# A change to a kernel

A Trainium2 kernel in raw Bass. Each change is traced through the code before it is run; then its result is given, and at the end why.

## The inputs

From the reference program:

~~~python
D_MODEL = 1024
BATCH = 1
SEQ = 512
DEPTH = 1
DEC_BATCH = 8
DEC_SEQ = 8
PAST_LEN = 2048
PAGE_SIZE = 128
A_GROUPS = ((128, 1), (512, 4), (2048, 16))
A_N_GROUPS = 3
A_HEADS = 8
A_HEAD_DIM = 64
A_WIDTH = A_HEADS * A_HEAD_DIM
A_STEPS = 128
A_BLOCK = 128
B_CHUNK = 128
B_GROUPS = 8
B_WIDTH = D_MODEL
B_GROUP_DIM = B_WIDTH // B_GROUPS
MOE_GROUPS = 4
MOE_EXPERTS_PER_GROUP = 4
MOE_EXPERTS = MOE_GROUPS * MOE_EXPERTS_PER_GROUP
MOE_TOP_K = 2
MOE_HIDDEN = 512
EPS = 1e-6
IN_COLS = 3 * A_N_GROUPS * A_WIDTH + 2 * B_WIDTH + 2 * D_MODEL
kernel_name = 'hybrid_dilated_attn_sgu_hmoe_step'
_drawn_inputs = setup_inputs
def setup_inputs(seed: int = 0) -> dict:
    key = jax.random.key(seed)
    ks = iter(jax.random.split(key, 40))
    def nrm(shape, scale):
        return jax.random.normal(next(ks), shape, jnp.float32) * scale
    L, D = DEPTH, D_MODEL
    x_prompt = nrm((BATCH, SEQ, D), 1.0)
    x_sample = nrm((DEC_BATCH, DEC_SEQ, D), 1.0)
    cache_kv_w128 = nrm((L, DEC_BATCH, min(A_GROUPS[0][0], PAST_LEN), 2, A_HEADS, A_HEAD_DIM), 1.0)
    cache_kv_w512 = nrm((L, DEC_BATCH, min(A_GROUPS[1][0], PAST_LEN), 2, A_HEADS, A_HEAD_DIM), 1.0)
    cache_kv_w2048 = nrm((L, DEC_BATCH, min(A_GROUPS[2][0], PAST_LEN), 2, A_HEADS, A_HEAD_DIM), 1.0)
    c_prompt = nrm((BATCH, D), 1.0)
    c_sample = nrm((DEC_BATCH, D), 1.0)
    return {
        'x_prompt': x_prompt,
        'x_sample': x_sample,
        'cache_kv_w128': cache_kv_w128,
        'cache_kv_w512': cache_kv_w512,
        'cache_kv_w2048': cache_kv_w2048,
        'c_prompt': c_prompt,
        'c_sample': c_sample,
        'w_ada': nrm((L, D, 6 * D), 0.5 * D ** -0.5),
        'b_ada': nrm((L, 6 * D), 0.02),
        'norm1_g': 1.0 + nrm((L, D), 0.05),
        'norm2_g': 1.0 + nrm((L, D), 0.05),
        'w_in': nrm((L, D, IN_COLS), D ** -0.5),
        'sgu_ln_g': 1.0 + nrm((L, B_WIDTH), 0.05),
        'sgu_ln_b': nrm((L, B_WIDTH), 0.02),
        'sgu_w': jnp.tril(nrm((L, B_GROUPS, B_CHUNK, B_CHUNK), B_CHUNK ** -0.5)),
        'sgu_b': 1.0 + nrm((L, B_GROUPS, B_CHUNK), 0.1),
        'w_pa': nrm((L, A_WIDTH, D), A_WIDTH ** -0.5),
        'w_pb': nrm((L, B_WIDTH, D), B_WIDTH ** -0.5),
        'w_o': nrm((L, D, D), D ** -0.5),
        'w_route_group': nrm((L, D, MOE_GROUPS), D ** -0.5),
        'b_route_group': nrm((L, MOE_GROUPS), 0.01),
        'w_route_expert': nrm((L, MOE_GROUPS, D, MOE_EXPERTS_PER_GROUP), D ** -0.5),
        'b_route_expert': nrm((L, MOE_GROUPS, MOE_EXPERTS_PER_GROUP), 0.01),
        'w_gate': nrm((L, MOE_EXPERTS, D, MOE_HIDDEN), D ** -0.5),
        'w_up': nrm((L, MOE_EXPERTS, D, MOE_HIDDEN), D ** -0.5),
        'w_down': nrm((L, MOE_EXPERTS, MOE_HIDDEN, D), MOE_HIDDEN ** -0.5),
        'normf_g': 1.0 + nrm((D,), 0.05),
        'w_ada_final': nrm((D, 2 * D), 0.5 * D ** -0.5),
        'b_ada_final': nrm((2 * D,), 0.02),
    }
def setup_inputs(seed=0):
    import zlib
    import numpy as np
    out = dict(_drawn_inputs(seed))
    spreads = {}
    factors = {'cache_kv_w128': 5.943,
     'cache_kv_w512': 2.905,
     'norm2_g': 3.394,
     'sgu_ln_b': 2.753,
     'sgu_b': 4.274,
     'b_route_group': 8.0,
     'b_route_expert': 8.0,
     'cache_kv_w2048': 4.329}
    for name, (base, spread) in spreads.items():
        noise = np.random.default_rng([zlib.crc32(name.encode()), seed]).standard_normal(out[name].shape)
        drawn = base * np.exp(spread * noise) if base else spread * noise
        out[name] = __import__('jax').numpy.asarray(drawn.astype(out[name].dtype))
    for name, factor in factors.items():
        out[name] = (out[name] * factor).astype(out[name].dtype)
    return out
~~~

## The kernel

This version passes the check below. Parts that the changes do not touch are left out, as marked.

~~~python
from contextlib import ExitStack
import numpy as np
import concourse.bass as bass
from concourse import mybir
F32 = mybir.dt.float32
F32R = mybir.dt.float32r
U32 = mybir.dt.uint32
ALU = mybir.AluOpType
ACT = mybir.ActivationFunctionType
AX = mybir.AxisListType
P = 128
D = 1024
KD = D // P
SEQ, NB, NT = 512, 8, 8
NS = NB * NT
TILES = 5
ROWS = [P] * 4 + [NS]
TOK = SEQ + NS
H, DH = 8, 64
# ... lines 20 to 23 left out
CH = 512
# ... lines 25 to 30 left out
SLOT = 4096
HALF = SLOT // 2
# ... lines 33 to 35 left out
KEYS = STEPS + NT
KT_SLOTS = 10
QUADS = ((0, 1), (1, 5), (5, 9), (9, 13))
WORK = 14936
# ... lines 40 to 44 left out
    at = 0
# ... lines 46 to 115 left out
def copy_keys(tp, KT, kTs, wait_keys_read):
    def copy(eng, unit, b, x):
# ... lines 118 to 128 left out
        if tp.users[u] == "act":
            unit.activation(dst[:, :, 0:STEPS], src, ACT.Copy).then_inc(tp.done(u), 1)
# ... lines 131 to 133 left out
class Ring:
# ... lines 135 to 137 left out
        self.users, self.first = [], {}
        self.turn, self.at, self.before = list(range(len(banks))), [], []
    def stage(self, name, uses, user):
        self.first[name] = len(self.users)
        self.users += [user] * uses
        for _ in range(uses):
            b = self.turn.pop(0)
            self.turn.append(b)
            earlier = [m for m, used in enumerate(self.at) if used == b]
            self.before.append(earlier[-1] if earlier else None)
            self.at.append(b)
    def rotate(self, turn):
        self.turn = list(turn)
    def bank(self, m):
        return self.banks[self.at[m]]
    def wait_empty(self, pe, m):
        if self.before[m] is not None:
            self.wait_emptied(pe, self.before[m])
    def wait_emptied(self, eng, m):
        user = self.users[m]
        eng.wait_ge(self.emptied[user], self.users[:m + 1].count(user))
    def wait_filled(self, eng, m):
        eng.wait_ge(self.filled, m + 1)
    def done(self, m):
        return self.emptied[self.users[m]]
def build(nc, t, out):
    ctx = ExitStack()
    with ctx:
        def sem(name):
            return ctx.enter_context(nc.semaphore(name))
# ... lines 168 to 172 left out
        WK0 = MIX0 + TILES * D
        KEPT0 = WK0 + WORK
        STAT0 = KEPT0 + 768 * 2 + 1536 + 2304
        base = -(-nc.sbuf_base // 32) * 32
        arena = ctx.enter_context(nc.sbuf_tensor("arena", [P, STAT0 + 672], F32))
        cst = ctx.enter_context(nc.sbuf_tensor("cst", [P, CONST_W], F32))
        kept, stat = arena[:, KEPT0:STAT0], arena[:, STAT0:STAT0 + 672]
        psum = ctx.enter_context(nc.psum_tensor("psum", [P, 8, CH], F32))
# ... lines 181 to 191 left out
        def at(start, *shape):
            return shaped(arena[:, start:start + int(np.prod(shape))], shape)
# ... lines 194 to 199 left out
        def parts(start, lo_start, *shape):
            return part(start, *shape), part(lo_start, *shape)
        def slot(n):
            return at((n % SLOTS) * SLOT, SLOT)
        def half_slot(n):
            first = (n % SLOTS) * SLOT
            return at(first, 4, CH), *parts(first + HALF, first, 4, CH)
        hT, hT_lo = parts(HT0, HT0 + KD * TOK, KD, TOK)
        h4_raw = at(HT0, KD, TOK)[:, :, SEQ:TOK]
        h4, h4_lo = parts(KEPT0, KEPT0 + KD * NS, KD, NS)
        mix = at(MIX0, TILES, D)
        mixc = at(MIX0, KD, SEQ)
        qTs = kept[:, 0:768].rearrange("p (g j n) -> p g j n", g=3, j=4)
        kTs = kept[:, 768:1536].rearrange("p (g j n) -> p g j n", g=3, j=4)
        vs = kept[:, 1536:3072].rearrange("p (g n) -> p g n", g=3)
        oT = kept[:, 3072:5376].rearrange("p (j n) -> p j n", j=4)
        mod = at(WK0, 3, 2, D)
        gain_rows, gainT = at(WK0 + 4096, P)[0:KD, :], at(WK0 + 4096 + P, KD)
        modT = at(WK0 + 4096 + P + KD, 2, KD, 9)
# ... lines 219 to 228 stand in the diff
        modbias = at(MIX0 + 2048, CH)
        junk1 = at(MIX0 + 3072, D)
        qn4 = at(MIX0 + 4 * CH, CH)
        kn = at(MIX0 + 2560, TILES, CH)
        vn = at(MIX0 + 5120, 4, CH)
        qT = at(MIX0 + 7168, 4, SEQ)
        kT = at(MIX0 + 9216, 4, SEQ)
        scs = [at(MIX0, H, 2 * P), at(MIX0 + 11264, H, 2 * P)]
        pT = at(MIX0 + 13312, 2, H, P)
        abias = at(MIX0 + 15360, 2, H, P)
        oe = at(MIX0 + 17408, 3, OW)
        cT, row_a = at(KEPT0 + 4608, KD, 32), at(KEPT0 + 4864, CH)
# ... lines 241 to 250 left out
        gain = at(WK0 + 6144, D)
        sga = at(WK0 + 7168, TILES, D)
        sgac = at(WK0 + 7168, KD, SEQ)
# ... lines 254 to 299 left out
        ahead = [at(WK0 + 12288, 4, CH), at(TAIL0 + 2 * D, 4, CH)]
# ... lines 301 to 304 left out
        LAST_BANKS = ((0, 1), (2, 3), (4, 7), (5, 6), (0, 1))
# ... lines 306 to 309 left out
        sgubT, sgubTs = stat[:, 640:648], stat[:, 648:656]
# ... lines 311 to 318 left out
        mm_filled, mm_act, mm_dve = sem("mm_filled"), sem("mm_act"), sem("mm_dve")
        tp_filled, tp_act, tp_dve = sem("tp_filled"), sem("tp_act"), sem("tp_dve")
        act_step, dve_step, pool_step = sem("act_step"), sem("dve_step"), sem("pool_step")
# ... lines 322 to 337 left out
        sgu_in, ln_in, lnvar, lnsqrt, vn_done, vout = (sem(n) for n in (
            "sgu_in", "ln_in", "lnvar", "lnsqrt", "vn_done", "vout"))
# ... lines 340 to 354 left out
        x2_done, y_zero, y_zeroed, spread_done, y_gathered, y_gated = (sem(n) for n in (
            "x2_done", "y_zero", "y_zeroed", "spread_done", "y_gathered", "y_gated"))
        pool_turn = sem("pool_turn")
        x1_in, x1_done, h2_done, rt_in, rt_exp_in, rt_exp, mask_done, rows_done, zero_out, tok_out = (
            sem(n) for n in ("x1_in", "x1_done", "h2_done", "rt_in", "rt_exp_in", "rt_exp", "mask_done", "rows_done",
# ... lines 360 to 365 stand in the diff
        lgT_filled, lgT_out, before_done = sem("lgT_filled"), sem("lgT_out"), sem("before_done")
        hot_done, hot_filled, slot_ready = sem("hot_done"), sem("hot_filled"), sem("slot_ready")
        kv_out, abias_in, scored, exped, oin_in, lse_dif, lse_exp, oc_done = (
            sem(n) for n in ("kv_out", "abias_in", "scored", "exped",
                             "oin_in", "lse_dif", "lse_exp", "oc_done"))
        mm = Ring([psum[:, b, :] for b in range(5)], mm_filled, mm_act, mm_dve)
        ada_bank = psum[:, 5, :]
        tp = Ring([psum[:, b, :] for b in (6, 7, 5)], tp_filled, tp_act, tp_dve)
        tp.rotate((0, 1))
        tp.stage("c", 2, "dve")
        tp.stage("h", 2 * TILES, "act")
        tp.stage("mod", 1, "dve")
        mm.stage("v", 2 * TILES, "act")
# ... lines 379 to 387 stand in the diff
        for g in range(3):
            if g == 0:
                mm.stage("q0", TILES, "act")
            mm.stage(f"k{g}", TILES, "dve")
            mm.stage(f"w{g}", TILES, "act")
            tp.stage(f"qk{g}", 1 + TILES, "act")
            for i in range(6):
                if i < 4:
                    mm.stage(f"s{g}{i}", 2 * len(GT[4 * g + i][2]), "dve")
                if i == 5 and g < 2:
                    mm.stage(f"q{g + 1}", TILES, "act")
                if i >= 2:
                    tp.stage(f"p{g}{i - 2}", 2 * len(GT[4 * g + i - 2][2]), "act")
                    mm.stage(f"o{g}{i - 2}", 1, "dve")
# ... lines 402 to 404 left out
        for b in range(NB + 2):
            if b < NB:
                for x in range(XT):
                    if b and x == PT_AT:
                        tp.stage(f"pt{b - 1}", 1, "dve")
                    tp.stage(f"kt{b}x{x}", 1, KT_USER[x])
                mm.stage(f"ss{b}", 1, "dve")
# ... lines 412 to 435 left out
        yd = dram("yd", (2 * TOK + CAP, D))
        slots_d = dram("slots_d", (E_ALL * EROWS + CAP, 3), U32)
        oscr = [dram(f"oscr{g}", (SEQ, OW)) for g in range(3)]
# ... lines 439 to 453 left out
        def put_chunks(name, last, w, js, between=None):
            for j, pair_ in zip(js, last):
                for m, h in zip(pair_, halves(w, j)):
                    put(name, [m], h)
                    split[-1] = True
                    if between is not None:
                        put_ada(between, 1)
# ... lines 461 to 467 stand in the diff
            return mm.first[name] + TILES * j + tile_order(name, j).index(i)
        def projected(name, n=1):
            return [(bank_of(name, j, 0), mm.first[name] + TILES * j + TILES - 1) for j in range(n)]
        def quarters(m):
            return [(mm.bank(m)[64 * q:64 * q + NS, 256 * q:256 * q + 256], slice(256 * q, 256 * q + 256)) for q in range(2)]
        def put_ada(G, count):
            w, _, col = ada[G]
            for _ in range(count):
                k = len(S0.get(f"ada{G}", []))
                put(f"ada{G}", [("ada", KD * G + k)],
                    w[k * P:(k + 1) * P, col * ADA_COLS:(col + 1) * ADA_COLS].unsqueeze(1))
# ... lines 479 to 481 left out
        put_chunks("gb", projected("gb", 2), w_in, [QKV // CH + 6 + j for j in range(2)])
        put_chunks("pb", projected("pb", 2), t["w_pb"][0], range(2))
        for g in range(3):
            for j, x in enumerate("qkw"):
                put_chunks(f"{x}{g}", projected(f"{x}{g}"), w_in, [3 * j + g], between=g + 1)
# ... lines 487 to 528 left out
        def wait_slot_read(eng, n):
# ... lines 530 to 532 left out
            else:
                eng.wait_ge(mm_filled, last + 1)
# ... lines 535 to 541 left out
        def wait_keys_read(eng, n):
            b, x = divmod(n, XT)
            quad = [x < x1_ for _, x1_ in QUADS].index(True)
            if quad == 3:
                eng.wait_ge(mm_filled, mm.first[f"ss{b}"] + 1)
            else:
                eng.wait_ge(kt_read, 3 * b + quad + 1)
        def store_rows(eng, G):
            eng.wait_ge(ada_out, G + 1)
            for j in range(4):
                r, at_ = 4 * (G - 1) + j, 32 * j
                cols = slice((r % 6) * CH, (r % 6 + 1) * CH)
                eng.dma_start(modp[r // 6:r // 6 + 1, cols], row_a[at_:at_ + 1, :]).then_inc(row_out, 16)
                eng.dma_start(mods[r // 6].rearrange("(b t) n -> b t n", t=NT)[:, :, cols],
                              row_a[at_ + 1:at_ + 9, :].unsqueeze(1).to_broadcast([NB, NT, CH])).then_inc(row_out, 16)
        def load_modulation(eng, norm):
            eng.wait_ge(row_out, 32 * (8, 12)[norm])
            for v, which in enumerate((2, 0, 1)):
                cols = slice(v * D, (v + 1) * D)
                eng.dma_start(mod[:, which, 0, :], modp[norm:norm + 1, cols].partition_broadcast(P)).then_inc(mod_in[norm], 16)
                eng.dma_start(mod[0:NS, which, 1, :], mods[norm, :, cols]).then_inc(mod_in[norm], 16)
        @block.sync
        def _(sp):
            sp.dma_start(x0[:, 0:4, :], t["x_prompt"][0].rearrange("(i p) d -> p i d", p=P)).then_inc(x_in, 16)
            sp.dma_start(x0[0:NS, 4, :], t["x_sample"].rearrange("b t d -> (b t) d")).then_inc(x_in, 16)
# ... lines 567 to 578 left out
            def load(w, e, at_, h):
# ... lines 580 to 582 left out
                sp.dma_start(expert_half(at_ + h)[0], src).then_inc(half_in[at_ + h], 16)
# ... lines 584 to 587 left out
            sp.wait_ge(mm_filled, mm.first["wo"] + 2 * TILES)
            for h in range(2):
                load(t["w_down"][0], 0, 4, h)
            sp.wait_ge(mm_filled, mm.first["lgT"] + TILES - 1)
# ... lines 592 to 597 left out
            sp.dma_start(ahead[0], gate1[:, 0:4, :]).then_inc(ahead_in[0], 16)
            sp.wait_ge(h2_out, 16 * TILES)
            sp.dma_start(ahead[1], gate1[:, 4:8, :]).then_inc(ahead_in[1], 16)
# ... lines 601 to 621 left out
        def _(pool):
# ... lines 623 to 647 left out
            pool.dma_start(sguw, t["sgu_w"][0].rearrange("g t s -> t g s")).then_inc(sgu_in, 16)
            pool.dma_start(stat[0:H, 384:512], t["sgu_b"][0]).then_inc(sgu_in, 16)
            pool.dma_start(lng, t["sgu_ln_g"].partition_broadcast(P)).then_inc(ln_in, 16)
            pool.dma_start(lnb, t["sgu_ln_b"].partition_broadcast(P)).then_inc(ln_in, 16)
            def add_shift(i, x, shift, scaled, done):
                n = ROWS[i]
                pool.wait_ge(scaled, i + 1)
                nc.gpsimd.tensor_tensor(x[0:n, :], x[0:n, :], shift[0:n, :], ALU.add).then_inc(done, 1)
            mm.wait_filled(pool, mm.first["v"])
            nc.gpsimd.memset(zeros, 0.0).then_inc(y_zero, 1)
# ... lines 658 to 663 stand in the diff
            pool.dma_start(out["sgu_v"], mix[0:NS, 4, :]).then_inc(vout, 16)
            for i in range(TILES):
                mm.wait_emptied(pool, bank_of("pb", 1, i))
                if i < 4:
                    pool.dma_start(mixd[:, i::4, :], mixc[:, i::4, :]).then_inc(mix_out, 16)
                else:
                    pool.dma_start(mixd4, mix[0:NS, 4, :]).then_inc(mix_out, 16)
            for g in range(3):
                if g == 0:
                    pool.wait_ge(mm_filled, mm.first["pb"] + 10)
                row_biases(g + 1)
                for kind in ((0, 1), (2,), (3,))[g]:
                    if kind < 2:
                        if kind == 0:
                            pool.wait_ge(mm_filled, mm.first["pb"] + 10)
# ... lines 679 to 693 left out
                for i in range(4):
                    if g == 2 and i == 3:
                        pool.wait_ge(mm_filled, mm.first["s23"] + 2)
# ... lines 697 to 705 left out
            for b in range(NB):
                if b >= 2:
                    pool.wait_ge(mm_filled, mm.first[f"so{b - 2}"] + 1)
# ... lines 709 to 711 left out
            pool.wait_ge(mm_filled, mm.first[f"ss{NB - 1}"] + 1)
            pool.dma_start(gain, t["norm2_g"].partition_broadcast(P)).then_inc(gain_in, 16)
# ... lines 714 to 719 left out
            pool.dma_start(brt[:, 0:4], t["b_route_group"].partition_broadcast(P)).then_inc(rt_in, 16)
            pool.dma_start(brt[:, 4:20], t["b_route_expert"].rearrange("a g e -> a (g e)").partition_broadcast(P)).then_inc(rt_in, 16)
# ... lines 722 to 726 left out
            pool.dma_start(mix[0:NS, 4, :], mixd4).then_inc(mix_back, 16)
# ... lines 728 to 735 left out
            pool.dma_start(gain, t["normf_g"].rearrange("(a n) -> a n", a=1).partition_broadcast(P)).then_inc(gain_in, 16)
            pool.wait_ge(h2_out, 16 * TILES)
            for e in range(3):
# ... lines 739 to 741 left out
                pool.indirect_dma_start(xg[:, e % 2, :], None, h2d, bass.IndirectOffsetOnAxis(
                    ap=slot_hot[:, e:e + 1], axis=0), bounds_check=TOK - 1, oob_is_err=False).then_inc(xg_in[e % 2], 16)
# ... lines 744 to 749 left out
            for par in range(2):
                pool.dma_start(yd[2 * TOK + par:2 * TOK + par + 1, :], h2d[par:par + 1, :]).then_inc(y_out[par], 16)
            pool.wait_ge(tok_out, 16 * 2 * TILES)
            pool.wait_ge(y_zeroed, 16 * (2 * TOK // P))
# ... lines 754 to 756 left out
            def fetch(pair_, par, turned, loads):
                row = ((pair_ % PAIRS) * 2 + par) * EROWS + (pair_ // PAIRS) * CAP
                pool.wait_ge(x_filled, turned)
# ... lines 760 to 762 left out
                pool.indirect_dma_start(xg[:, par, :], None, h2d, bass.IndirectOffsetOnAxis(
                    ap=slot_u[:, par, 0:1], axis=0), bounds_check=TOK - 1, oob_is_err=False).then_inc(xg_in[par], 16)
# ... lines 765 to 795 left out
        def _(pe):
# ... lines 797 to 799 left out
            def transposes(first, u, n, pieces):
                tp.wait_empty(pe, first + u)
                bank = tp.bank(first + u)
                for k, a in enumerate(pieces):
                    ins = nc.tensor.transpose(bank[0:a.shape[-1], k * n:k * n + a.shape[0]], a,
                                              c_("ident", a.shape[0])[:, 0:a.shape[0]])
                ins.then_inc(tp_filled, 1)
# ... lines 807 to 825 left out
            def project(name, lhs, j, g=0, ada_from=None, ahead=(None, None), at_=(1, 1), between=None):
                for half in range(2):
                    tiles = range(4) if paired(name, j) else range(TILES)
                    for i in tiles:
                        if i == at_[half] and ahead[half] is not None:
                            samples_product(*ahead[half], 1 - half)
                        half_product(name, lhs, j, g, half, i)
                        if between is not None:
                            between(half, i)
                    if ada_from is not None:
                        ada_step(g + 1, ada_from + half)
            def samples_product(name, j, lhs, half):
# ... lines 838 to 843 left out
                for k in range(4):
                    for out_, cols in quarters(m):
                        ins = nc.tensor.matmul(out_, lhs[:, 4 * half + k, :], raw[:, k, cols],
                                               start=(half == 0 and k == 0), stop=(half == 1 and k == 3))
                ins.then_inc(samples_read if half == 0 else mm_filled, 1)
            def half_product(name, lhs, j, g, half, i):
                n = S0[name][2 * j + half]
                half_wait(n)
                _, w_hi, w_lo = half_slot(n)
                m = bank_of(name, j, i)
                if half == 0:
                    mm.wait_empty(pe, m)
# ... lines 856 to 862 stand in the diff
                        tally(mm_filled)
                    return
                for k in range(4):
                    if name == "wo":
                        hi, lo = (x[:, k, i * P:(i + 1) * P] for x in mixP[half]) if i < 4 else (x[:, 4 * half + k, :] for x in mix4)
                    else:
                        hi, lo = (perm(x[:, 4 * half + k, :], g, i) for x in lhs) if i < 4 else (
                            h4[:, 4 * half + k, :], h4_lo[:, 4 * half + k, :])
                    three_passes(mm.bank(m)[0:ROWS[i], :], hi, lo, w_hi[:, k, :], w_lo[:, k, :],
                                 half == 0 and k == 0, half == 1 and k == 3)
                if half == 1:
                    tally(mm_filled)
# ... lines 875 to 896 left out
            H_PARTS = (hT, hT_lo)
            def first_rows(n):
# ... lines 899 to 902 left out
                for k in range(4):
                    pe.wait_ge(h_lo, k + 1)
                    for i in range(4):
                        rows = slice(i * P, (i + 1) * P)
# ... lines 907 to 910 left out
            half_product("v", H_PARTS, 0, 0, 0, 4)
            pe.wait_ge(h_lo, KD)
            for i in range(TILES):
                if i == 4:
                    samples_product("v", 1, h4_raw, 0)
                half_product("v", H_PARTS, 0, 0, 1, i)
            project("v", H_PARTS, 1, ahead=(("v", 1, h4_raw), ("u", 0, h4_raw)))
            pe.wait_ge(sgu_in, 32)
            for half in range(2):
                transposes(tp.first["sgu"], half, P, [sguw[:, 4 * half + k, :] for k in range(4)])
            transposes(tp.first["sgu"], 2, H, [stat[0:H, 384:512]])
            tp.wait_emptied(pe, tp.first["sgu"] + 2)
            m = tp.first["rep"]
            tp.wait_empty(pe, m)
            nc.tensor.matmul(tp.bank(m)[0:NS, 0:NS], c_("rep", NT), sguT[0:NT, :, 0:NT], start=True, stop=True)
            nc.tensor.matmul(tp.bank(m)[0:NS, NS:NS + H], c_("rep", NT), sgubT[0:NT, :],
                             start=True, stop=True).then_inc(tp_filled, 1)
# ... lines 928 to 962 stand in the diff
                        m = mm.first[f"s{g}{i}"] + 2 * kk + par
                        mm.wait_empty(pe, m)
                        for j in range(4):
                            ins = nc.tensor.matmul(mm.bank(m)[:, j * P:(j + 1) * P],
# ... lines 967 to 969 left out
                        ins.then_inc(mm_filled, 1)
            def tile_values(g, i, keys):
# ... lines 972 to 981 left out
                for hp in range(H):
# ... lines 983 to 988 left out
                ins.then_inc(mm_filled, 1)
# ... lines 990 to 992 left out
            for g in range(3):
# ... lines 994 to 1015 left out
                if g < 2:
                    project(f"q{g + 1}", H_PARTS, 0, g=g + 1, ada_from=0, ahead=ahead_of(f"q{g + 1}", f"k{g + 1}"),
                            at_=(1, 3))
# ... lines 1019 to 1036 left out
            def quad_scores(b, quad):
# ... lines 1038 to 1040 left out
                cols = slice(g * KEYS, (g + 1) * KEYS)
# ... lines 1042 to 1052 left out
                ins.then_inc(mm_filled if quad == 3 else kt_read, 1)
# ... lines 1054 to 1065 left out
            def attend(b):
# ... lines 1067 to 1084 left out
                ins.then_inc(mm_filled, 1)
# ... lines 1086 to 1119 left out
            for c in range(2):
# ... lines 1121 to 1129 left out
                for i in range(TILES):
# ... lines 1131 to 1140 left out
                    ins.then_inc(mm_filled, 1)
# ... lines 1142 to 1147 left out
            for i in range(TILES):
# ... lines 1149 to 1155 left out
                if i == 4:
                    tp.wait_emptied(pe, tp.first["mix"] + 1)
# ... lines 1158 to 1165 left out
            def routed(i):
# ... lines 1167 to 1178 left out
                ins.then_inc(mm_filled if i else lgT_filled, 1)
            def folded(i):
# ... lines 1181 to 1188 left out
                if i == TILES - 1:
                    ins.then_inc(mm_filled, 1)
# ... lines 1191 to 1216 left out
            nc.tensor.matmul(tp.bank(m)[:, 0:80], c_("before"), mask.rearrange("p i e -> p (i e)"), start=True, stop=False)
# ... lines 1218 to 1295 left out
            for i in range(TILES):
# ... lines 1297 to 1302 left out
                for c in range(2):
                    u, cols = psum[0:n, LAST_BANKS[i][c], :], slice(c * CH, (c + 1) * CH)
# ... lines 1305 to 1308 left out
                    nc.tensor.matmul(u, spread[:, 2, i, 0:n], yb[:, 1, cols], start=False, stop=True).then_inc(y_gathered, 1)
        @block.scalar
        def _(act):
            steps = [0]
            def own(ins):
                steps[0] += 1
                ins.then_inc(act_step, 1)
                act.wait_ge(act_step, steps[0])
# ... lines 1317 to 1326 left out
            def split_to(last):
                for n in range(parted[0], min(last + 1, N_SLOTS)):
                    if split[n]:
                        raw, hi, _ = half_slot(n)
                        act.wait_ge(slot_in[n % SLOTS], slot_total[n])
                        nc.scalar.activation(hi, raw, ACT.Copy).then_inc(hi_done, 1)
                    parted[0] = n + 1
            def turn_hi(first, u, n, dst):
                tp.wait_filled(act, first + u)
                nc.scalar.activation(dst, tp.bank(first + u)[:, 0:4 * n].rearrange("p (k n) -> p k n", k=4),
                                     ACT.Copy).then_inc(turned_hi, 1)
# ... lines 1338 to 1353 left out
            for i in range(TILES):
                for half in range(2):
                    ks = slice(4 * half, 4 * half + 4)
# ... lines 1357 to 1360 left out
            for k in range(KD):
                x = h_raw[:, k, 0:SEQ]
                own(nc.scalar.activation(x, x, ACT.Identity, scale=modT[:, 1, k, 0:1], bias=modT[:, 0, k, 0:1]))
                nc.scalar.activation(hT[:, k, 0:SEQ], x, ACT.Copy).then_inc(h_hi, 1)
                if k == KD // 2 - 1:
                    act.wait_ge(h4_set, 1)
                    nc.scalar.activation(h4, h4_raw, ACT.Copy).then_inc(h4_hi, 1)
                    split_to(S0["v"][1])
            split_to(S0["v"][3])
            def empty_tiles(name, j, dst, func, cols, scale=1.0, turned=None):
                for i in tile_order(name, j):
                    n = ROWS[i]
                    if i == 4 and paired(name, j):
                        empty_samples(bank_of(name, j, 4), dst[0:NS, 4, cols], func, scale)
                    elif turned is not None and i < 4:
                        empty(mm, bank_of(name, j, i), turned[:, cols.start // P + i, :], P, func, scale)
                    else:
                        empty(mm, bank_of(name, j, i), dst[0:n, i, cols], n, func, scale)
            for j in range(2):
                split_to(S0["v"][3] + 2 * j)
                empty_tiles("v", j, mix, ACT.Gelu_apprx_tanh, slice(j * CH, (j + 1) * CH))
            split_to(S0["u"][3])
            act.wait_ge(lnvar, 1)
# ... lines 1384 to 1390 stand in the diff
                empty_tiles("gb", j, mix, ACT.Sigmoid, slice(j * CH, (j + 1) * CH), turned=mixc)
# ... lines 1392 to 1400 stand in the diff
                for i in range(4):
                    if i == 1:
                        split_to(S0[f"k{g}"][0])
                    m = bank_of(f"q{g}", 0, i)
# ... lines 1405 to 1407 left out
                    empty(mm, m, dst, P, ACT.Copy, scale=DH ** -0.5, src=src)
            def exponentials(g, i, keys):
                nk, job, sc = len(keys), 4 * g + i, scs[i % 2]
                act.wait_ge(scored, job + 1)
                for hp in range(H):
                    ins = nc.scalar.activation(sc[:, hp, 0:nk * P], sc[:, hp, 0:nk * P], ACT.Exp,
                                               bias=oe[:, job % 3, AW + hp:AW + hp + 1],
                                               accum_out=oe[:, job % 3, AW + H + hp:AW + H + hp + 1])
                ins.then_inc(exped, 1)
            def turned(g, i, keys):
# ... lines 1418 to 1449 left out
            for b in range(NB + 2):
# ... lines 1451 to 1459 left out
                if b >= 2:
                    u = tp.first[f"ot{b - 2}"]
                    tp.wait_filled(act, u)
                    nc.scalar.activation(oT[:, :, SEQ + (b - 2) * NT:SEQ + (b - 1) * NT],
                                         tp.bank(u)[:, 0:4 * NT].rearrange("p (j n) -> p j n", j=4),
                                         ACT.Copy).then_inc(tp_act, 1)
# ... lines 1466 to 1481 left out
            for c in range(2):
                mm.wait_emptied(act, mm.first["pa"] + TILES * c + 3)
                nc.scalar.activation(mixP[c][0], mixc[:, 4 * c:4 * c + 4, :], ACT.Copy).then_inc(mix_hi, 1)
# ... lines 1485 to 1495 left out
            def turned_z(i, half):
                ks = slice(4 * half, 4 * half + 4)
# ... lines 1498 to 1508 left out
            def logits_out(i):
# ... lines 1510 to 1512 left out
                else:
                    act.wait_ge(lgT_filled, 1)
                    nc.scalar.activation(dst, ada_bank[:, 0:P], ACT.Copy).then_inc(lgT_out, 1)
# ... lines 1516 to 1530 left out
            def high(at_, loads):
                raw, hi, _ = expert_half(at_)
                act.wait_ge(half_in[at_], loads)
                nc.scalar.activation(hi, raw, ACT.Copy).then_inc(e_hi, 1)
            def tokens_high(par, n, c):
                act.wait_ge(x_filled, n * 2 + c + 1)
                nc.scalar.activation(xgT[:, par, 4 * c:4 * c + 4, :],
                                     psum[:, c, :].rearrange("p (k n) -> p k n", k=4), ACT.Copy).then_inc(x_hi, 1)
            def hidden_high(done):
                act.wait_ge(at_filled, done)
                nc.scalar.activation(acT, psum[:, 4, :].rearrange("p (k n) -> p k n", k=4), ACT.Copy).then_inc(at_hi, 1)
# ... lines 1542 to 1564 left out
            def ahead_high(h):
                act.wait_ge(ahead_in[h], 16)
                act.wait_ge((gate_read, gate_filled)[h], 1)
                nc.scalar.activation(expert_half(h)[1], ahead[h], ACT.Copy).then_inc(e_hi, 1)
# ... lines 1569 to 1602 left out
        def _(dve):
            steps = [0]
            def own(ins):
                steps[0] += 1
                ins.then_inc(dve_step, 1)
                dve.wait_ge(dve_step, steps[0])
            V = nc.vector
            parted, turned_by_act = [0], [0]
            def split_to(last):
                for n in range(parted[0], min(last + 1, N_SLOTS)):
                    if split[n]:
                        raw, hi, lo = half_slot(n)
                        dve.wait_ge(hi_done, halves_to[n])
                        wait_samples_read(dve, n)
                        V.tensor_tensor(lo, raw, hi, ALU.subtract).then_inc(lo_done, 1)
                    parted[0] = n + 1
            def turn_lo(first, u, n, hi, lo, copies=1):
                turned_by_act[0] += copies
# ... lines 1621 to 1630 stand in the diff
            m = tp.first["c"]
            dve.wait_ge(const_in, 16)
            tp.wait_filled(dve, m)
            V.tensor_copy(cT[:, :, 0:9], tp.bank(m)[:, 0:KD * 9].rearrange("p (k n) -> p k n", n=9)).then_inc(tp_dve, 1)
            tp.wait_filled(dve, m + 1)
# ... lines 1636 to 1640 left out
            for i in range(TILES):
                n = ROWS[i]
                V.tensor_scalar(x0[0:n, i, :], x0[0:n, i, :], rs[0:n, i:i + 1], None, ALU.mult).then_inc(x_scaled, 1)
# ... lines 1644 to 1648 left out
            turned = tp.bank(m).rearrange("p (q v n) -> p v q n", q=4, v=4)
            for c in range(2):
                ks = slice(4 * c, 4 * c + 4)
                V.scalar_tensor_tensor(out=modT[:, 1, ks, :], in0=turned[:, 2 + c, :, 0:9], scalar=1.0,
                                       in1=gainT[:, ks].unsqueeze(2).to_broadcast([P, 4, 9]), op0=ALU.add, op1=ALU.mult)
                ins = V.tensor_copy(modT[:, 0, ks, :], turned[:, c, :, 0:9])
            ins.then_inc(tp_dve, 1)
            split_to(S0["v"][0])
            def rows_low(k):
                dve.wait_ge(h_hi, k + 1)
                V.tensor_tensor(hT_lo[:, k, 0:SEQ], h_raw[:, k, 0:SEQ], hT[:, k, 0:SEQ], ALU.subtract).then_inc(h_lo, 1)
# ... lines 1660 to 1668 left out
            V.tensor_tensor(h4_lo, h4_raw, h4, ALU.subtract).then_inc(h4_lo_set, 1)
# ... lines 1670 to 1673 left out
            for half in range(2):
                m = tp.first["sgu"] + half
                tp.wait_filled(dve, m)
                V.tensor_tensor(sguT[:, 4 * half:4 * half + 4, :], tp.bank(m)[:, :].rearrange("p (g n) -> p g n", g=4),
                                c_("tril").unsqueeze(1).to_broadcast([P, 4, P]), ALU.mult).then_inc(tp_dve, 1)
            m = tp.first["sgu"] + 2
            tp.wait_filled(dve, m)
            V.tensor_copy(sgubT, tp.bank(m)[:, 0:H]).then_inc(tp_dve, 1)
            for i in (4, 0, 1, 2, 3):
# ... lines 1683 to 1686 left out
                for half in range(2):
                    ins = V.bn_stats(bns[0:n, i, 6 * half:6 * half + 6], mix[0:n, i, half * CH:(half + 1) * CH])
# ... lines 1689 to 1694 left out
            V.tensor_copy(sgubTs[0:NS, :], tp.bank(m)[0:NS, NS:NS + H]).then_inc(dve_step, 1)
            steps[0] += 1
            V.tensor_tensor(sguTs[0:NS].rearrange("p g (b t) -> p g b t", b=NB),
                            tp.bank(m)[0:NS, 0:NS].rearrange("p (g t) -> p g t", g=H).unsqueeze(2).to_broadcast([NS, H, NB, NT]),
                            c_("blkt", NS).rearrange("p (b t) -> p b t", b=NB).unsqueeze(1).to_broadcast([NS, H, NB, NT]),
# ... lines 1700 to 1703 left out
            for i in range(TILES):
                n = ROWS[i]
                v = mix[0:n, i, :]
                if i in (2, 4):
                    split_to(S0["u"][2 + i // 4])
# ... lines 1709 to 1731 stand in the diff
                split_to(S0["pb"][1 + 2 * j])
                for i in tile_order("pb", j):
                    n = ROWS[i]
                    m = bank_of("pb", j, i)
                    x = mixc[:, 4 * j + i, :] if i < 4 else mix[0:n, i, j * CH:(j + 1) * CH]
                    if i == 1:
                        split_to((S0["pb"][2], S0["q0"][0])[j])
                    mm.wait_filled(dve, m)
                    mm.wait_emptied(dve, bank_of("gb", j, i))
                    for src, cols in quarters(m) if i == 4 else [(mm.bank(m), slice(0, CH))]:
                        ins = V.tensor_tensor(x[:, cols], src, x[:, cols], ALU.mult)
                    ins.then_inc(mm_dve, 1)
            def add_bias(g, i, keys):
# ... lines 1745 to 1747 left out
                for kk in range(nk):
                    for par in range(2):
# ... lines 1750 to 1752 left out
                        V.tensor_tensor(sc[:, 4 * par:4 * par + 4, kk * P:(kk + 1) * P],
                                        mm.bank(m)[:, :].rearrange("p (j n) -> p j n", j=4),
                                        abias[:, kind, 4 * par:4 * par + 4, :], ALU.add).then_inc(mm_dve, 1)
# ... lines 1756 to 1760 left out
            def copy_out(g, i):
                m = mm.first[f"o{g}{i}"]
                mm.wait_filled(dve, m)
                V.tensor_copy(oe[:, (4 * g + i) % 3, 0:AW], mm.bank(m)[:, :]).then_inc(mm_dve, 1)
# ... lines 1765 to 1772 left out
            for g in range(3):
# ... lines 1774 to 1776 left out
                for i in tile_order(f"k{g}", 0):
# ... lines 1778 to 1784 left out
                    ins.then_inc(mm_dve, 1)
# ... lines 1786 to 1799 left out
            def group_differences():
# ... lines 1801 to 1803 left out
                V.tensor_tensor(fw, nm, nmin.unsqueeze(2).to_broadcast([P, 4, 3, H]), ALU.subtract).then_inc(lse_dif, 1)
# ... lines 1805 to 1851 left out
            for b in range(NB + 1):
                if b == NB:
                    split_to(S0["ga0"][1])
                if b < NB:
# ... lines 1856 to 1868 left out
                    V.tensor_tensor(ssc[:, b % 2, :, :], mm.bank(m)[:, 0:3 * KEYS].rearrange("p (g n) -> p g n", g=3),
                                    sbias, ALU.add).then_inc(mm_dve, 1)
# ... lines 1871 to 1874 left out
                    V.tensor_scalar(sf[:, b % 2, :], nm, smin[:, 0:1], None, ALU.subtract).then_inc(s_max, 1)
# ... lines 1876 to 1881 left out
                if b < NB:
# ... lines 1883 to 1893 left out
                    V.tensor_tensor(pnew.rearrange("p (g n) -> p g n", g=3), p[:, :, P:KEYS],
                                    f.unsqueeze(2).to_broadcast([P, 3, NT]), ALU.mult).then_inc(pn_ready, 1)
                if b >= 1:
# ... lines 1897 to 1901 left out
                    V.tensor_tensor(om, mm.bank(m), c_("dmask"), ALU.mult).then_inc(mm_dve, 1)
# ... lines 1903 to 1909 left out
            def mix_low(c):
                hi, lo = mixP[c]
                dve.wait_ge(mix_hi, c + 1)
                V.tensor_tensor(lo, mixc[:, 4 * c:4 * c + 4, :], hi, ALU.subtract).then_inc(mix_lo, 1)
            for c in range(2):
# ... lines 1915 to 1917 left out
                for i in range(TILES):
# ... lines 1919 to 1927 left out
                    V.tensor_tensor(x, x, s_, ALU.add).then_inc(mm_dve, 1)
# ... lines 1929 to 1943 left out
            for half in range(2):
                ks = slice(4 * half, 4 * half + 4)
# ... lines 1946 to 1962 left out
            for j in range(2):
# ... lines 1964 to 1967 left out
                for i in range(TILES):
# ... lines 1969 to 1972 left out
                    V.tensor_tensor(gt_tmp[0:n, :], mm.bank(m)[0:n, :], mod[0:n, 2, s, j * CH:(j + 1) * CH],
                                    ALU.mult).then_inc(mm_dve, 1)
# ... lines 1975 to 1989 left out
            V.tensor_tensor(lg, mm.bank(m)[:, 0:20 * TILES].rearrange("p (i n) -> p i n", i=TILES),
                            rs.unsqueeze(2).to_broadcast([P, TILES, 20]), ALU.mult).then_inc(mm_dve, 1)
# ... lines 1992 to 2023 left out
            V.tensor_tensor(eg, lg[:, :, 0:4], wide(sc5), ALU.subtract).then_inc(rt_exp_in, 1)
            V.tensor_tensor(w2, e2m, e1m, ALU.subtract).then_inc(rt_exp_in, 1)
# ... lines 2026 to 2039 left out
            def low(at_, made, raw=None):
                slot_raw, hi, lo = expert_half(at_)
                raw = slot_raw if raw is None else raw
                dve.wait_ge(e_hi, made)
                V.tensor_tensor(lo, raw, hi, ALU.subtract).then_inc(e_lo, 1)
# ... lines 2045 to 2074 left out
            def tokens_low(par, n, c):
                dve.wait_ge(x_hi, n * 2 + c + 1)
                V.tensor_tensor(xgT_lo[:, par, 4 * c:4 * c + 4, :], psum[:, c, :].rearrange("p (k n) -> p k n", k=4),
                                xgT[:, par, 4 * c:4 * c + 4, :], ALU.subtract).then_inc(x_lo, 1)
            def hidden_low(done):
                dve.wait_ge(at_hi, done)
                V.tensor_tensor(acT_lo, psum[:, 4, :].rearrange("p (k n) -> p k n", k=4), acT,
                                ALU.subtract).then_inc(at_lo, 1)
# ... lines 2083 to 2118 left out
            def add_experts(i):
                n, s = ROWS[i], i // 4
                y, x = yg[0:n, i, 0, :], x1[0:n, i, :]
                for c in range(2):
                    cols = slice(c * CH, (c + 1) * CH)
                    dve.wait_ge(y_gathered, 2 * i + c + 1)
                    V.tensor_tensor(y[:, cols], psum[0:n, LAST_BANKS[i][c], :], mod[0:n, 2, s, cols], ALU.mult).then_inc(y_gated, 1)
# ... lines 2126 to 2172 left out
~~~

## The check

Each version is built for the chip and then run in the instruction-level simulator with its race detector on. The run must end, and the outputs must be finite and agree with the reference within bounds. A version can fail by a data race, a semaphore race, a deadlock, NaN or inf, wrong values, a read of memory that it has not written, or a refusal by the build. The simulator fills memory that was never written with NaN and refuses most reads of bytes that still belong to an earlier tile.

## Change 1, to the kernel above

~~~diff
--- before.py
+++ after.py
@@ -219,10 +219,12 @@
         h_raw = shaped(nc.alloc_sbuf_tensor_at("h_raw", [P, KD * TOK], F32, offset=base + 4 * (HT0 + KD * TOK))[:, :], (KD, TOK))
         lng, lnb = at(WK0 + 5120, D), at(WK0 + 6144, D)
         x0 = at(WK0 + 7168, TILES, D)
-        obT, obT_lo = parts(WK0, KEPT0, KD, TOK)
-        ob4_raw = at(WK0, KD, TOK)[:, :, SEQ:TOK]
-        sguw = at(WK0 + 12288, H, P)
+        xc = at(WK0 + 7168, KD, SEQ)
+        obP = [parts(WK0 + half * HALF, KEPT0 + half * HALF, 4, SEQ) for half in range(2)]
+        ob4_raw = at(WK0 + SLOT, KD, NS)
+        sguw = sgub = at(WK0 + 12288, H, P)
         sguT = at(WK0 + 13312, H, P)
+        sgu_sum = at(WK0 + 5120, 2, CH)
         sguTs = at(WK0 + 14336, H, NS)
         crow = at(MIX0, D)
         modrow = at(MIX0 + 1024, CH)
@@ -360,6 +362,7 @@
                              "zero_out", "tok_out"))
         vn_scaled = sem("vn_scaled")
         mix_hi, mix_lo = sem("mix_hi"), sem("mix_lo")
+        sgub_in, ob_hi, ob_lo = sem("sgub_in"), sem("ob_hi"), sem("ob_lo")
         sq2, var2, sqrt2 = sem("sq2"), sem("var2"), sem("sqrt2")
         h2_out, wrt_zero, shift_in = sem("h2_out"), sem("wrt_zero"), sem("shift_in")
         z_done, sqa = pair("z_done"), sem("sqa")
@@ -379,9 +382,9 @@
         tp.stage("sgu", 3, "dve")
         tp.stage("rep", 1, "dve")
         mm.stage("u", 2 * TILES, "act")
-        mm.stage("sgu", 2 * TILES, "dve")
+        mm.stage("sgu", H, "dve")
+        mm.stage("sgu4", 2, "dve")
         tp.stage("ob4", 2, "act")
-        tp.stage("ob", 2 * (TILES - 1), "dve")
         mm.stage("gb", 2 * TILES, "act")
         mm.stage("pb", 2 * TILES, "dve")
         GT = [(g, i, [i - 1, i] if g == 0 and i else [i]) for g in range(3) for i in range(4)]
@@ -461,7 +464,7 @@
         def paired(name, j):
             return name != "wo" and (name, j) not in (("v", 0), ("gb", 0))
         def columns_first(name):
-            return name[0] == "q" or name in ("gb", "pb", "ga0", "ga1")
+            return name[0] in "qu" or name in ("gb", "pb", "ga0", "ga1")
         def tile_order(name, j):
             return (4, 0, 1, 2, 3) if paired(name, j) else (0, 1, 2, 3, 4)
         def bank_of(name, j, i):
@@ -658,6 +661,8 @@
             pool.wait_ge(y_zero, 1)
             for r in range(2 * TOK // P):
                 pool.dma_start(yd[r * P:(r + 1) * P, :], zeros).then_inc(y_zeroed, 16)
+            tp.wait_filled(pool, tp.first["sgu"] + 1)
+            pool.dma_start(sgub, t["sgu_b"].rearrange("a g t -> a (g t)").partition_broadcast(P)).then_inc(sgub_in, 16)
             for i in range(TILES):
                 add_shift(i, mix[:, i, :], lnb, vn_scaled, vn_done)
             pool.wait_ge(vn_done, TILES)
@@ -856,7 +861,7 @@
                 if columns_first(name) and i < 4:
                     cols = slice(i * P, (i + 1) * P)
                     for k in range(4):
-                        hi, lo = (x[:, 4 * half + k, 0:SEQ] for x in lhs)
+                        hi, lo = (x[:, k, :] for x in obP[half]) if name == "pb" else (x[:, 4 * half + k, 0:SEQ] for x in lhs)
                         three_passes(mm.bank(m), w_hi[:, k, cols], w_lo[:, k, cols], hi, lo,
                                      half == 0 and k == 0, half == 1 and k == 3)
                     if half == 1:
@@ -928,35 +933,35 @@
             project("u", H_PARTS, 0, ahead=(("u", 0, h4_raw), ("u", 1, h4_raw)), at_=(1, 2))
             project("u", H_PARTS, 1, ahead=(("u", 1, h4_raw), None))
             tp.wait_emptied(pe, tp.first["rep"])
-            for i in range(TILES):
-                pe.wait_ge(vn_done, i + 1)
-                for half in range(2):
-                    m = mm.first["sgu"] + 2 * i + half
-                    mm.wait_empty(pe, m)
-                    for k in range(4):
-                        g = 4 * half + k
-                        n = ROWS[i]
-                        ins = nc.tensor.matmul(mm.bank(m)[0:n, k * P:(k + 1) * P],
-                                               (sguT[:, g, :] if i < 4 else sguTs[0:NS, g, :]),
-                                               mix[0:n, i, g * P:(g + 1) * P], start=True, stop=True)
-                    ins.then_inc(mm_filled, 1)
+            for g in range(H):
+                m = mm.first["sgu"] + g
+                mm.wait_empty(pe, m)
+                for i in range(4):
+                    if g == 0:
+                        pe.wait_ge(vn_done, i + 1)
+                    ins = nc.tensor.matmul(mm.bank(m)[:, i * P:(i + 1) * P], mix[:, i, g * P:(g + 1) * P], sguT[:, g, :],
+                                           start=True, stop=True)
+                ins.then_inc(mm_filled, 1)
+            pe.wait_ge(vn_done, TILES)
+            for half in range(2):
+                m = mm.first["sgu4"] + half
+                mm.wait_empty(pe, m)
+                for k in range(4):
+                    g = 4 * half + k
+                    ins = nc.tensor.matmul(mm.bank(m)[0:NS, k * P:(k + 1) * P], sguTs[0:NS, g, :],
+                                           mix[0:NS, 4, g * P:(g + 1) * P], start=True, stop=True)
+                ins.then_inc(mm_filled, 1)
             project("gb", H_PARTS, 0, ahead=(None, ("gb", 1, h4_raw)), at_=(4, 4))
-            def turn_ob(i):
-                mm.wait_emptied(pe, mm.first["sgu"] + 2 * i + 1)
-                for half in range(2):
-                    transposes(tp.first["ob4"] if i == 4 else tp.first["ob"], half if i == 4 else 2 * i + half, ROWS[i],
-                               [x0[0:ROWS[i], i, (4 * half + k) * P:(4 * half + k + 1) * P] for k in range(4)])
-            def turn_between(half, i):
-                if half == 0 and i < 3:
-                    turn_ob(i + 1)
+            mm.wait_emptied(pe, mm.first["sgu4"] + 1)
+            for half in range(2):
+                transposes(tp.first["ob4"], half, NS, [x0[0:NS, 4, (4 * half + k) * P:(4 * half + k + 1) * P] for k in range(4)])
+            def ob4_turned(half, i):
                 if half == 1 and i == 1:
                     tp.wait_emptied(pe, tp.first["ob4"] + 1)
-            turn_ob(4)
-            turn_ob(0)
-            project("gb", H_PARTS, 1, ahead=(("gb", 1, h4_raw), ("pb", 0, ob4_raw)), at_=(1, 2), between=turn_between)
-            tp.wait_emptied(pe, tp.first["ob"] + 7)
-            project("pb", (obT, obT_lo), 0, ahead=(("pb", 0, ob4_raw), ("pb", 1, ob4_raw)))
-            project("pb", (obT, obT_lo), 1, ahead=(("pb", 1, ob4_raw), ("q0", 0, h4_raw)))
+            project("gb", H_PARTS, 1, ahead=(("gb", 1, h4_raw), ("pb", 0, ob4_raw)), at_=(1, 2), between=ob4_turned)
+            pe.wait_ge(ob_lo, 2)
+            project("pb", None, 0, ahead=(("pb", 0, ob4_raw), ("pb", 1, ob4_raw)))
+            project("pb", None, 1, ahead=(("pb", 1, ob4_raw), ("q0", 0, h4_raw)))
             def tile_scores(g, i, keys):
                 for kk, kt in enumerate(keys):
                     for par in range(2):
@@ -1384,7 +1389,7 @@
             nc.scalar.activation(lnr, lnr, ACT.Sqrt).then_inc(lnsqrt, 1)
             for j in range(2):
                 split_to(S0["u"][3] + 2 * j)
-                empty_tiles("u", j, x0, ACT.Gelu_apprx_tanh, slice(j * CH, (j + 1) * CH))
+                empty_tiles("u", j, x0, ACT.Gelu_apprx_tanh, slice(j * CH, (j + 1) * CH), turned=xc)
             act.wait_ge(vout, 16)
             for j in range(2):
                 split_to(S0["gb"][3] + 2 * j)
@@ -1392,9 +1397,9 @@
                 if j == 0:
                     for half in range(2):
                         turn_in(tp.first["ob4"], half, NS, ob4_raw[:, 4 * half:4 * half + 4, :])
-                    for i in range(4):
-                        for half in range(2):
-                            turn_hi(tp.first["ob"], 2 * i + half, P, obT[:, 4 * half:4 * half + 4, i * P:(i + 1) * P])
+                    for half in range(2):
+                        mm.wait_emptied(act, mm.first["sgu"] + 4 * half + 3)
+                        nc.scalar.activation(obP[half][0], xc[:, 4 * half:4 * half + 4, :], ACT.Copy).then_inc(ob_hi, 1)
             split_to(S0["q0"][1])
             def copy_q(g):
                 empty_samples(bank_of(f"q{g}", 0, 4), qn4[0:NS, :], ACT.Copy, scale=DH ** -0.5)
@@ -1621,10 +1626,6 @@
                 dve.wait_ge(turned_hi, turned_by_act[0])
                 V.tensor_tensor(lo, tp.bank(first + u)[:, 0:4 * n].rearrange("p (k n) -> p k n", k=4), hi,
                                 ALU.subtract).then_inc(tp_dve, 1)
-            def turn_tile_lo(name, i, hi, lo):
-                for half in range(2):
-                    ks, cols = slice(4 * half, 4 * half + 4), slice(i * P, i * P + ROWS[i])
-                    turn_lo(tp.first[name], 2 * i + half, ROWS[i], hi[:, ks, cols], lo[:, ks, cols])
             V.memset(stat[:, 152:256], 1.0).then_inc(stat_set, 1)
             dve.wait_ge(stat_set, 1)
             own(V.memset(cT, 0.0))
@@ -1709,23 +1710,29 @@
                 own(V.tensor_scalar(v, v, mv[0:n, i, 0:1], lnr[0:n, i:i + 1], ALU.subtract, ALU.mult))
                 V.tensor_tensor(v, v, lng[0:n, :], ALU.mult).then_inc(vn_scaled, 1)
             split_to(S0["gb"][1])
-            for i in range(TILES):
-                n = ROWS[i]
-                for half in range(2):
-                    m = mm.first["sgu"] + 2 * i + half
-                    mm.wait_filled(dve, m)
-                    for k in range(4):
-                        g = 4 * half + k
-                        u = x0[0:n, i, g * P:(g + 1) * P]
-                        b = (sgubT if i < 4 else sgubTs)[0:n, g:g + 1]
-                        ins = V.scalar_tensor_tensor(out=u, in0=mm.bank(m)[0:n, k * P:(k + 1) * P], scalar=b, in1=u,
-                                                     op0=ALU.add, op1=ALU.mult)
-                    ins.then_inc(mm_dve, 1)
+            dve.wait_ge(sgub_in, 16)
+            for g in range(H):
+                m = mm.first["sgu"] + g
+                mm.wait_filled(dve, m)
+                s = sgu_sum[:, g % 2, :]
+                own(V.tensor_tensor(s.rearrange("p (i t) -> p i t", i=4), mm.bank(m).rearrange("p (i t) -> p i t", i=4),
+                                    sgub[:, g, :].unsqueeze(1).to_broadcast([P, 4, P]), ALU.add))
+                V.tensor_tensor(xc[:, g, :], s, xc[:, g, :], ALU.mult).then_inc(mm_dve, 1)
+            for half in range(2):
+                m = mm.first["sgu4"] + half
+                mm.wait_filled(dve, m)
+                for k in range(4):
+                    g = 4 * half + k
+                    u = x0[0:NS, 4, g * P:(g + 1) * P]
+                    ins = V.scalar_tensor_tensor(out=u, in0=mm.bank(m)[0:NS, k * P:(k + 1) * P], scalar=sgubTs[0:NS, g:g + 1],
+                                                 in1=u, op0=ALU.add, op1=ALU.mult)
+                ins.then_inc(mm_dve, 1)
             split_to(S0["gb"][2])
             dve.wait_ge(y_zeroed, 16 * (2 * TOK // P))
-            for i in range(4):
-                turn_tile_lo("ob", i, obT, obT_lo)
-                if i == 0:
+            for half in range(2):
+                dve.wait_ge(ob_hi, half + 1)
+                V.tensor_tensor(obP[half][1], xc[:, 4 * half:4 * half + 4, :], obP[half][0], ALU.subtract).then_inc(ob_lo, 1)
+                if half == 0:
                     split_to(S0["gb"][3])
             split_to(S0["pb"][0])
             for j in range(2):
~~~

### Trace

1. The hunks in order.
- Views: `xc` at WK0+7168 [8,512]; `obP` replaces `obT`; `ob4_raw` moves to WK0+4096; `sgub` aliases `sguw`; `sgu_sum` at WK0+5120.
- Semaphores `sgub_in, ob_hi, ob_lo`.
- Rings: mm "sgu" goes from 10 to 8 uses plus "sgu4" 2; tp "ob" (8 uses) is removed.
- `columns_first` now takes "u".
- Pool: a DMA of `sgu_b` into `sgub`.
- `half_product`: "pb" reads `obP[half]`.
- PE: per-group sgu products, then sgu4, ob4 transposes, and a wait on `ob_lo`.
- ACT: u is emptied into `xc`; two copies make the hi halves.
- DVE: `turn_tile_lo` is gone; the bias and product are done per group; two subtractions make the lo halves.

2. Addresses, relative to WK0. `xc` is 7168..11264. `x0` tile 4 is 11264..12288, so the two are disjoint. `obP` hi halves are 0..2048 and 2048..4096, and `ob4_raw` is 4096..4608. Together they span the 4608 words of the old `obT`. The lo halves are KEPT0..4096, inside the old `obT_lo`. `sgu_sum` is 5120..6144, exactly `lng`. `sgub` is 12288..13312, with `sguT` after it. The arena does not grow.

3. Is u in the right layout? With columns first, the stationary operand is `w_hi[:, k, cols]` (128 columns) and the moving operand is hT over 512 tokens, so the bank holds features × tokens. `empty_tiles` writes `turned[:, cols.start // P + i, :]`: j=0 gives groups 0..3 and j=1 gives groups 4..7. The sample tile goes to `dst[0:NS, 4, cols]`. `name[0] in "qu"` catches only the q names and u among the printed names. u was already paired, so its fill order 4,0,1,2,3 is unchanged.

4. The sgu product: lhsT is `mix[:, i, g*P:...]` (s × f) and rhs is `sguT[:, g, :]` (s × t). The output [f,t] is the sum over s of v[s,f]·W[t,s], the transpose of the old result. The bias depends on t and g, and `sgub[:, g, :]` broadcast over i gives exactly that. Each bank takes four `start=True` products on disjoint columns. Clearing bits harms no open sum, since each product is complete by itself, and the Trainium skill's PSUM page says the clear leaves data alone.

5. Ring order: u has indices 0..9 and sgu has 10..17, with five banks. sgu g=0 waits for u index 5, so all of u j=0 is emptied and `xc[:, 0]` exists. g=3 waits for index 8, and `xc[:, 3]` is index 4. g=4 waits for index 9, and `xc[:, 4]` is index 6. g=5 waits for sgu 0, and PE order has already covered index 9. g=7 follows likewise. sgu4 half 0 (index 18) waits for sgu 3. Total uses are still ten, so gb starts on the same bank. The removed tp uses are eight, an even number over two banks.

6. `sgub` overwrites `sguw`: could the transposes still be reading? `tp.wait_filled(pool, tp.first["sgu"] + 1)` needs both transpose sets, which cover groups 0..3 and 4..7. The third set reads `stat`. DVE reads only after `sgub_in` reaches 16, the sole DMA's full count. PE reaches those transposes without needing later Pool work, so the new Pool wait creates no cycle there.

7. The DMA's shapes: the destination is [128,8,128], and the source is `a (g t)` = [1,1024] broadcast to 128 partitions. Element counts agree at 1024 per partition and the order g,t is the same. The dimensions do not match literally. In `put_ada` the printed code pairs equal ranks, with `.unsqueeze(1)`. Whether the builder compares shapes or only sizes is not printed, and the Trainium skill does not say. This stays an open build risk.

8. `sgu_sum` over `lng`: tiles 0..3 are covered by `vn_done`, but g=0 does not wait for tile 4's vn. Could the g=0 write meet tile 4's `lng` read? Both are DVE instructions, the read earlier in a strict FIFO queue, with the split's subtraction between them if pending. The Trainium skill's Vector page describes a pipeline flush before the next instruction starts and warns about read-after-write, whereas this is a write after a read. Pool's shift reads `lnb` at 6144, not this region. The order holds.

9. Inside the DVE loop: `own(...)` waits for s before the multiply reads it, which meets the stale-read warning. Slot g%2 is rewritten two trips later, and trip g+1's `own` completion lies behind multiply g. `mm_dve` increments on the multiply, after the PSUM read has completed. One PSUM input with one SBUF broadcast is legal. The final product has two SBUF inputs, both starting at partition 0.

10. ACT's hi halves: `mm.wait_emptied(act, sgu + 4*half + 3)` demands multiply 3, then 7, which are the groups copied. DVE subtracts after `ob_hi` 1, then 2, and so also behind its own multiplies. Does the lo half at KEPT0 destroy h4, needed by gb j=0 tile 4? ACT issues ob_hi only after `empty_tiles("gb", 0, ...)`, which waits for all five gb0 tiles to fill. The h4 reads are complete. `y_zeroed` is still awaited before the lo writes.

11. Does gb overwrite `mix` too early? A gb bank fills after all sgu and sgu4 products in PE order, and ACT writes `mixc` only after that. `vout` is still awaited for the sample row. PE waits `vn_done` 1..4 and then 5 before sgu4.

12. Deadlock around ob: PE finishes gb0, waits for sgu4 to be emptied (DVE needs nothing from gb1 for that), and transposes. ACT finishes gb0, turns ob4, and makes hi 0 and hi 1. DVE does split gb[2], lo 0, split gb[3], lo 1. gb[3]'s split may wait for the samples product at gb1 half 0, i=1, which needs only gb[2]'s parts and raw gb[3]. PE's `ob_lo` wait comes after gb1. ACT's gb[3] hi part was made before gb0's empties. No cycle appears.

13. `ob4_raw`: ACT writes it in `turn_in`; `ob4_turned` waits at half 1, i=1, and the pb sample reads it at i=2. `lhs[:, 4*half+k, :]` fits [KD,NS]. pb tile 4 is always paired, so `lhs=None` is never indexed. `obP[half]` gives hi and lo as [P,4,SEQ], matching `x[:, k, :]`.

14. Removed counts: eight `turn_hi` and eight `turn_lo` go together, so `turned_hi` stays aligned. Later tenants of these bytes: `vn` and `qT` follow q0/w0 fills, behind the pb reads. `abias` at WK0+10240 covers `xc` groups 6 and 7, and Pool waits for `mm.first["pb"] + 10`, which PE reaches only after `ob_lo` 2. The location of `zeros` is left out; hi and lo writes stay inside the ranges of the old ones.

15. Weighing: layout, bias, ring counts and reuse all close. The riskiest new access is the lo write over h4 at KEPT0, closed by `dve.wait_ge(ob_hi, half + 1)` behind gb0's empties. What remains is the DMA's shape difference and the `lng` reuse without a semaphore. The forecast is a pass.

Verdict before the run: it passes the check (chance of passing: 77 in 100).

### Result

The version failed with a data race.

~~~text
RaceCondition: Single-core race (core 0)
WRITE(arena) without proper synchronization with prior op READ(arena) which is DVE instruction #71, but this WRITE is only synchronized with DVE instructions through #70.
Prior Instruction I-7880 : DVE TensorTensor wait:S[dve_step]>=20 out=[dt.float32@arena_set+29696:[[51704, 64], [1, 1024]]] in=[dt.float32@arena_set+29696:[[51704, 64], [1, 1024]], dt.float32@arena_set+35840:[[51704, 64], [1, 1024]]] op=AluOpType.mult  update:S[vn_scaled]++1
Current Instruction I-7887 : DVE TensorTensor wait:S[mm_filled]>=21 out=[dt.float32@arena_set+35840:[[51704, 128], [1, 512]]] in=[dt.float32@psum_set:[[4096, 128], [1, 512]], dt.float32@arena_set+43008:[[51704, 128], [0, 4], [1, 128]]] op=AluOpType.add  update:S[dve_step]++1
~~~

## Trying a fix

Prior I-7880, DVE #71, is `V.tensor_tensor(v, v, lng[0:n, :], ALU.mult)` of tile 4: 64 rows, second input at 35840, incrementing `vn_scaled`. Current I-7887 is the g = 0 sum into `sgu_sum`, also at 35840. Its `mm_filled` wait of 21 reaches DVE only through #70, the preceding `own` that completes `dve_step` 20: the first product banks wait for `vn_done` 1 to 4, never for tile 4's fifth. Step 8 took queue order for completion. `sgu_sum = at(WK0 + 5120, 2, CH)` set the fault off by reusing `lng`. A repair can wait for all five scaling multiplies before the first sum; `vn_scaled` counts exactly those, without involving Pool. Trip g + 2's rewrite needs nothing more: trip g + 1's `own` sum stands behind multiply g.

~~~diff
--- before.py
+++ after.py
@@ -1712,4 +1712,5 @@
             split_to(S0["gb"][1])
             dve.wait_ge(sgub_in, 16)
+            dve.wait_ge(vn_scaled, TILES)
             for g in range(H):
                 m = mm.first["sgu"] + g
~~~

`vn_scaled` gets one increment per tile, five in all, each from a DVE instruction issued before the new wait. The wait therefore ends, adds no cycle, and proves every `lng` read complete before either half of `sgu_sum` is written. No count or space total changes. The remaining risk is a second fault that the race hid, chiefly at the `KEPT0` lo halves, at `ob4_raw`, or in left-out tenants of those bytes; the printed waits appear to cover them. Chance of passing: 86 in 100.

The patched version passed the check.

The pass confirms that the reuse of `lng` was the only fault the check met; the patched version was not run on a chip. `dve.wait_ge(vn_scaled, TILES)` cures it and gives up only an overlap of the fifth scaling multiply with the first sum. "Its `mm_filled` wait of 21 reaches DVE only through #70" is inexact: by `vn_done` that wait reaches tile 3's multiply, and `dve_step` supplies #70. The printed lines show no second place to mend.

## Why change 1 failed

The message shows the rule at work: this checker wants a completed wait or an explicit drain even between two DVE instructions in one queue, where the later one overwrites bytes that the earlier one reads. Before the change, bias and product were one instruction writing into `x0`, so no scratch lay on `lng` here. Harm on a chip is unclear: the Trainium skill's Vector page describes a flush after each instruction, but lets an instruction that is not held start earlier, and its stale-data measurements concern read after write.

The trace in hindsight. Step 8 went wrong. It found the pair, noted that "g=0 does not wait for tile 4's vn", and closed with "Both are DVE instructions, the read earlier in a strict FIFO queue". The flush was cited without its exception for instructions that are not held, and the lack of a stated hazard for a write after a read served as proof.

The code pointed the other way: `own` increments `dve_step` and waits on it between dependent DVE instructions, while the multiply increments only `vn_scaled`, which no printed DVE line of the failing version waited on. The subtraction of `split_to` that step 8 offered as a separator carries `lo_done` and no DVE wait on the multiply.

Step 15 then named the lo write over h4 as riskiest and left the `lng` reuse "without a semaphore" as a remainder. Step 7's doubt about the shapes of the `sgub` DMA is not a fault: the patched version keeps that line, and it built and passed. Step 5's indices leave out the ten v uses: in the ring u has 10..19 and the group products 20..27, which changes none of its bank reasoning because ten is a multiple of five.

To carry over. When scratch written by an engine is laid over an operand that the same engine read shortly before, follow the new writer's waits back to the completion of the last such read, last trip included; queue order alone does not satisfy this checker.
